# A change to a kernel

A Trainium2 kernel in Tile. Each change is traced through the code before it is run; then its result is given, and at the end why.

## The inputs

From the reference program:

~~~python
D_MODEL = 1024
BATCH = 1
SEQ = 128
DEPTH = 2
DEC_BATCH = 1
DEC_SEQ = 256
PAST_LEN = 128
GRID_W = 64
N_MIXERS = 2
N_S5_LAYERS = (DEPTH + 1) // 2
N_LRU_LAYERS = DEPTH // 2
S5_GROUP = 16
S5_GROUPS = D_MODEL // S5_GROUP
S5_STATE = 64
LRU_WIDTH = D_MODEL
LRU_BLOCKS = 16
LRU_BLOCK = LRU_WIDTH // LRU_BLOCKS
LRU_C = 8.0
CONV_W = 4
CONV_LEFT = 2
D_FF = 2816
ALPHA = (2.0 * DEPTH) ** 0.25
BETA = (8.0 * DEPTH) ** -0.25
LN_EPS = 1e-5
F32 = jnp.float32
kernel_name = "hybrid_s5_rglru_macaron_diffusion_step"
~~~

The reference program's inputs, by name, type and shape:

~~~text
x_prompt: float32 [1, 128, 1024]
x_sample: float32 [1, 256, 1024]
c: float32 [1, 1024]
state_s5: float32 [1, 1, 2, 2, 64, 64]
state_lru: float32 [1, 1, 2, 1024]
c_ctx: float32 [1024]
ada_w: float32 [2, 1024, 9216]
ada_b: float32 [2, 9216]
ln_g: float32 [2, 3, 1024]
ln_b: float32 [2, 3, 1024]
ffn_w_up: float32 [2, 2, 1024, 5632]
ffn_w_down: float32 [2, 2, 2816, 1024]
s5_w_in: float32 [1, 1024, 1024]
s5_a_re: float32 [1, 2, 64, 64]
s5_a_im: float32 [1, 2, 64, 64]
s5_log_dt: float32 [1, 2, 64]
s5_b_re: float32 [1, 64, 64, 16]
s5_b_im: float32 [1, 64, 64, 16]
s5_c_re: float32 [1, 64, 16, 64]
s5_c_im: float32 [1, 64, 16, 64]
s5_d: float32 [1, 1024]
s5_w_glu: float32 [1, 1024, 2048]
lru_w_in: float32 [1, 1024, 2048]
lru_conv_w: float32 [1, 4, 1024]
lru_conv_b: float32 [1, 1024]
lru_w_a: float32 [1, 2, 16, 64, 64]
lru_b_a: float32 [1, 2, 1024]
lru_w_x: float32 [1, 2, 16, 64, 64]
lru_b_x: float32 [1, 2, 1024]
lru_lambda: float32 [1, 2, 1024]
lru_w_out: float32 [1, 1024, 1024]
~~~

## The kernel

This version passes the check below. Parts that the changes do not touch are left out, as marked.

~~~python
from contextlib import ExitStack
import numpy as np
import concourse.bass as bass
from concourse import mybir
F32 = mybir.dt.float32
F32R = mybir.dt.float32r
I32 = mybir.dt.int32
ET = mybir.EngineType
AF = mybir.ActivationFunctionType
OP = mybir.AluOpType
PSUM = bass.MemoryType.PSUM
DRAM = bass.MemoryType.DRAM
D = 1024
NP, NS = 128, 256
N = NP + NS
KT = 8
FT = 22
ALPHA = 4.0 ** 0.25
EPS = 1e-5
Q = 8
NC_ = 49
ADA_BUFS = 3
ADA_VEC = [(0, 2, 2)] + [(1, s, kind) for s in range(3) for kind in range(3)]
NX = N + 4
CP = 64
LAG = 22
OSV = 1, 1, 1, 1, 0, 0, 0, 0
PRO = 3
AHEAD = 7
SK = 0
ADAS = 4, 2
STG = 5
COLS = ((0, NP, 0), (NP, N, 1))
def vw(t, off, dims, p0=0, np_=None):
    ps, n = t.ap[0]
    n = n if np_ is None else np_
    return bass.AP(t.tensor, t.offset + p0 * ps + off, [[ps, n]] + [list(d) for d in dims])
def backbone(ctx, tc, a, o):
    nc = tc.nc
    V, S, G, PE = nc.vector, nc.scalar, nc.gpsimd, nc.tensor
    def pool(name, bufs=1, **k):
        return ctx.enter_context(tc.tile_pool(name=name, bufs=bufs, **k))
    def phase(st, name, side="left"):
        return st.enter_context(tc.tile_pool(name=name, bufs=1, side=side, reuse_waits="tile"))
# ... lines 45 to 56 left out
    def psum():
        return mmp.tile([128, 512], F32, name="mm", tag="mm")
    def psaux():
        return aux.tile([128, 512], F32, name="aux", tag="aux")
    def wtile():
        return scr.tile([128, N], F32, name="w", tag="w", bufs=4)
    cond = const.tile([128, KT, 38], F32, name="cond")
    G.memset(cond, 0.0)
    cs = sml.tile([128, KT, 2], F32, name="cs", tag="gs")
    nc.sync.dma_start(cs, a["cond"])
    mod = {}
    for l in range(2):
        for s in range(3):
            mod[l, s] = const.tile([128, 3, KT, 2], F32, name=f"mod{l}{s}")
    def ada_chunks():
        for l in range(2):
            for s in range(3):
                groups = [[(0, tp), (1, tp)] for tp in range(4)] if (l, s) == (0, 0) else \
                    [[(kind, tp) for tp in range(4)] for kind in (0, 1)]
                for group in groups + [[(2, tp) for tp in range(4)]]:
                    if (l, s, group[0][0]) in ADA_VEC:
                        vec_todo.extend((l, s, group[0][0], t) for t in range(KT))
                        continue
                    for j in range(len(group)):
                        for kh in range(2):
                            yield l, s, group, j, kh
# ... lines 83 to 90 left out
    def ada_room(pool, bufs):
        assert not any(x[2] for x in ada_loaded)
        ada_extra[:] = pool, bufs, 0
    def ada_load(cap=99, q=nc.gpsimd):
        while ada_todo and len(ada_loaded) < min(cap, ADA_BUFS + ada_extra[1]):
            extra = ada_extra[2] < ada_extra[1]
            pool = ada_extra[0] if extra else adp
            w = pool.tile([128, 4, 256], F32, name="adaw", tag="adaw", bufs=ada_extra[1] if extra else ADA_BUFS)
            ada_extra[2] += extra
            c = ada_todo.pop(0)
            l, s, group, j, kh = c
            kind, tp = group[j]
            q.dma_start(w, a["ada_w"][l, s, kind * 4 + tp, kh])
            ada_loaded.append((c, w, extra))
    def ada_fill(n=1, load=True, bank=psaux, flush=True):
        for _ in range(n):
# ... lines 107 to 120 left out
            if kh == 1:
                if j == 0:
                    ada_acc[1] = evp.tile([128, 256], F32, name="adae", tag="adae")
# ... lines 124 to 128 left out
    def vec_pool():
        st = ExitStack()
        vec[3] = vp = phase(st, "vec")
        vec[:2] = vp.tile([128, 2, D], F32, name="cb"), adp.tile([128, 512], mybir.dt.bfloat16, name="dump", tag="adaw", bufs=ADA_BUFS)
        nc.sync.dma_start(vec[0], bass.AP(a["condr"].tensor, 0, [[0, 128], [1, 2 * D]]))
        S.activation(vec[0], vec[0], AF.Silu)
        return st
    def ada_vec():
# ... lines 137 to 141 left out
        if t == 0:
            vec[2] = vec[3].tile([128, KT, 2, 2], F32, name="part", tag="part")
# ... lines 144 to 149 left out
        if t == KT - 1:
# ... lines 151 to 153 left out
            ada_done.update((l, s, kind, tp) for tp in range(4))
    def ada_flush(bank=psaux):
        while ada_pend:
            l, s, group, ev = ada_pend.pop(0)
            ps = bank()
            n = len(group)
            for c in range(2):
                PE.matmul(ps[:, 8 * c:8 * c + 8], ev[:, 128 * c:128 * c + 128], sel, start=True, stop=True)
            t = lambda k, tp: k * 8 + tp * 2
            t0, dt = t(*group[0]), t(*group[1]) - t(*group[0])
            V.tensor_tensor(vw(mod[l, s], 2 * t0, [[2, 2], [2 * dt, n], [1, 2]]), vw(ps, 0, [[8, 2], [2, n], [1, 2]]),
                            vw(ada_b, (l * 3 + s) * 24 + t0, [[1, 2], [dt, n], [0, 2]]), op=OP.add)
            ada_done.update((l, s, *x) for x in group)
    def ada_need(l, s, kinds=(0, 1, 2), tps=range(4), flush=True):
        while True:
            need = [x for x in ((l, s, k, t) for k in kinds for t in tps) if x not in ada_done]
            if not need or not flush and ada_pend:
                return
            if need[0][:3] in ADA_VEC:
                ada_vec()
            elif any((l, s, *x) in need for p in ada_pend for x in p[2] if p[:2] == (l, s)) or not ada_loaded:
                ada_flush()
            else:
                ada_fill(load=ada_extra[0] is None)
                if ada_extra[0] is not None:
                    ada_load(len(ada_loaded) + len(ada_todo) - 48, q=nc.sync)
    def load_const(name):
        t = const.tile(list(a[name].shape), F32, name="c_" + name)
        nc.sync.dma_start(t, a[name])
        return t
# ... lines 184 to 190 left out
    r = act.tile([128, KT, N], F32, name="r")
    def load_x(*ks):
        for k in ks:
            nc.sync.dma_start(r[:, k, :], a["x"][k])
    load_x(0, 1)
    zero = const.tile([1, 32], F32R, name="zero")
    G.memset(zero.bitcast(F32), 0.0)
    omean = const.tile([128, 1], F32, name="omean")
    G.memset(omean, 1.0 / D)
    hh = act.tile([128, KT, 392], F32R, name="hh")
    hl = act.tile([128, KT, 392], F32R, name="hl")
    lag = const.tile([128, 6, KT], F32, name="lag")
    lab = const.tile([128, 6, KT], F32, name="lab")
    def fetched(src, n):
        raw = rawp.tile([128, 1024], F32, name="raw", tag="raw")
        nc.sync.dma_start(raw[:, :n], src)
        return raw
    def split_raw(raw, n, E=S):
        hi = hip.tile([128, 1024], F32R, name="hi", tag="hi")
        lo = lop.tile([128, 1024], F32R, name="lo", tag="lo")
        if E is S:
            S.activation(hi[:, :n], raw[:, :n], AF.Copy)
        else:
            E.tensor_copy(hi[:, :n], raw[:, :n])
        V.tensor_tensor(lo[:, :n], raw[:, :n], hi[:, :n], op=OP.subtract)
        return hi, lo
    def stream(src, n):
        return split_raw(fetched(src, n), n)
    def mm3(ps, w, c, xh, xl, start, stop):
        hi, lo = w
        PE.matmul(ps, hi[:, c:c + 128], xh, start=start, stop=False)
        PE.matmul(ps, hi[:, c:c + 128], xl, start=False, stop=False)
        PE.matmul(ps, lo[:, c:c + 128], xh, start=False, stop=stop)
    def load_pairs(srcs):
        return [[stream(src[:, kh * 1024:kh * 1024 + 1024], 1024) for src in srcs] for kh in range(2)]
    def pairs(w, n, xh, xl, at={}):
        ps = [(psum(), psum()) for _ in w[0]]
        for k in range(KT):
            if k in at:
                at[k]()
            for i, t in enumerate(w[k // 4]):
                if (k, i) in at:
                    at[k, i]()
                for ag in range(2):
                    mm3(ps[i][ag][:, :n], t, k % 4 * 256 + ag * 128, xh[:, k, :n], xl[:, k, :n], k == 0, k == KT - 1)
        return ps
    def load_singles(srcs):
        return [stream(src, 1024) for src in srcs]
    def singles(w, n, xh, xl, at={}):
        ps = [psum() for _ in w]
        for k in range(KT):
            if k in at:
                at[k]()
            for i, t in enumerate(w):
                mm3(ps[i][:, :n], t, k * 128, xh[:, k, :n], xl[:, k, :n], k == 0, k == KT - 1)
        return ps
    def params(i, t0=0, t1=KT, out=None):
        m = mod[divmod(i, 3)]
        if out is None:
            out = (sml.tile([128, KT, 2], F32, name="gs", tag="gs"), sml.tile([128, KT, 2], F32, name="bs", tag="bs"))
# ... lines 251 to 260 left out
    def split_act(src, k, n):
        S.activation(hh[:, k, :n], src, AF.Copy)
        V.tensor_tensor(hl[:, k, :n], src, hh[:, k, :n], op=OP.subtract)
    def modulate(k, gs, bs):
        h = wtile()
        for c0, c1, g in COLS:
            S.activation(h[:, c0:c1], r[:, k, c0:c1], AF.Identity, bias=bs[:, k, g:g + 1], scale=gs[:, k, g:g + 1])
        split_act(h, k, N)
    class Norm:
        def __init__(self, i):
            self.i = i
            self.sums = (scr.tile([128, N], F32, name="sum1", tag="sum1", bufs=1),
                         scr.tile([128, N], F32, name="sum2", tag="sum2", bufs=1))
            self.last = []
            self.st = ExitStack()
            if i < 5:
# ... lines 277 to 279 left out
                self.ph = pp.tile([128, KT, NX], F32R, name="ph")
                self.pl = pp.tile([128, KT, NX], F32R, name="pl")
# ... lines 282 to 285 left out
        def add(self, m):
# ... lines 287 to 290 left out
            else:
                sq = wtile()
                S.activation(sq, r[:, m, :], AF.Square)
                if self.i == 5 and m == KT - 1:
                    self.last = [(r[:, m, :], sq)]
                    return
                V.tensor_tensor(s1, s1, r[:, m, :], op=OP.add)
                V.tensor_tensor(s2, s2, sq, op=OP.add)
            if self.i < 5:
                w = wtile()
                for c0, c1, g in COLS:
                    S.activation(w[:, c0:c1], r[:, m, c0:c1], AF.Copy, scale=self.gs[:, m, g:g + 1])
                S.activation(self.ph[:, m, :N], w, AF.Copy)
                V.tensor_tensor(self.pl[:, m, :N], w, self.ph[:, m, :N], op=OP.subtract)
        def pre(self, load, group, srcs, n, then, early):
            srcs = [srcs[j:j + n] for j in range(0, len(srcs), n)]
            w, ps = [load(srcs[0])], []
            for j in range(len(srcs)):
                if j + 1 < len(srcs):
                    w.append(load(srcs[j + 1]))
                ps = ps + group(w[j], NX, self.ph, self.pl, {0: {4: self.stats}, 1: {4: self.spread}}.get(j, {}))
            nxt = load(then)
            early(ps)
            self.rest()
            return ps, nxt
        def stats(self):
            st = psaux()
            terms = [self.sums, *self.last]
            PE.matmul(st[:, 0:6], vw(zero, 0, [[0, 128]]), zero[:, 0:6], start=True, stop=False)
            for e, t in enumerate(terms):
                for j in range(2):
                    for c in range(3):
                        PE.matmul(st[:, j * 3 + c:j * 3 + c + 1], t[j][:, 128 * c:128 * c + 128], omean,
                                  start=False, stop=e == len(terms) - 1 and (j, c) == (1, 2))
            t = lambda n, w=3: sml.tile([128, w], F32, name=n, tag=n)
            mv, t3, nv, yn = t("mv", 6), t("t3"), t("nv"), t("yn", 6)
            y3, nm = yn[:, 0:3], yn[:, 3:6]
            E = V if self.i == 5 else G
# ... lines 329 to 334 left out
            for _ in range(3):
                E.tensor_tensor(t3, y3, y3, op=OP.mult)
                E.tensor_tensor(t3, t3, nv, op=OP.mult)
                if E is V:
                    V.scalar_tensor_tensor(y3, t3, 1.5, y3, op0=OP.add, op1=OP.mult)
                    continue
# ... lines 341 to 344 left out
            hi, lo = (sml.tile([128, 6], F32R, name=n, tag=n) for n in ("sthi", "stlo"))
# ... lines 346 to 348 left out
        def spread(self):
            self.rs = scr.tile([128, N], F32, name="rs", tag="rs", bufs=1)
            self.ms = scr.tile([128, N], F32, name="ms", tag="ms", bufs=1)
            for j, dst in enumerate((self.rs, self.ms)):
                ps = psaux()
                for c in range(3):
                    for e, v in enumerate(self.stat):
                        PE.matmul(ps[:, c * 128:c * 128 + 128], vw(v, 3 * j + c, [[0, 128]]), identr,
                                  start=e == 0, stop=e == 1)
                S.activation(dst, ps[:, :N], AF.Copy)
        def rest(self):
            i = self.i
            for k in range(KT):
                V.tensor_tensor(r[:, k, :], r[:, k, :], self.rs, op=OP.mult)
                V.tensor_tensor(r[:, k, :], r[:, k, :], self.ms, op=OP.add)
                modulate(k, self.gs, self.bs)
                G.tensor_scalar(r[:, k, :], r[:, k, :], lag[:, i, k:k + 1], lab[:, i, k:k + 1],
                                op0=OP.mult, op1=OP.add)
        def final(self):
            i = self.i
            on = {k: G if k in (2, 5) else V for k in range(KT)}
            scale = lambda k: on[k].tensor_tensor(r[:, k, :], r[:, k, :], self.rs, op=OP.mult)
            with tc.manual_schedule(engines={ET.DVE, ET.Activation, ET.Pool}):
                scale(0)
                scale(2)
                scale(1)
                for k in (0, 1, 3, 2, 4, 6, 5, 7):
                    if k > 2:
                        scale(k)
                    on[k].tensor_tensor(r[:, k, :], r[:, k, :], self.ms, op=OP.add)
                    S.activation(r[:, k, :], r[:, k, :], AF.Identity, bias=ln_b[:, i, k:k + 1],
                                 scale=ln_g[:, i, k:k + 1])
                    nc.sync.dma_start(o["y"][k], r[:, k, :])
        def apply(self, ps):
            gw = sml.tile([128, 4], F32, name="gw", tag="gw", bufs=4)
            V.tensor_copy(gw, ps[:, N:NX])
            t = wtile()
            V.tensor_tensor(t, ps[:, :N], self.rs, op=OP.mult)
            for c0, c1, g in COLS:
                V.scalar_tensor_tensor(t[:, c0:c1], self.ms[:, c0:c1], gw[:, g:g + 1], t[:, c0:c1],
                                       op0=OP.mult, op1=OP.add)
            return t, (gw[:, 2:3], gw[:, 3:4])
        def close(self):
            self.st.close()
    def ffn(i, splits, prev, side, before_last=None, first=None):
# ... lines 394 to 396 left out
        gate = sml.tile([128, KT, 2], F32, name="gate", tag="gate")
        nf0 = sum(splits[:1])
        zs = []
        def finish(z):
            zh = zp.tile([128, N], F32R, name="zh", tag="zh", bufs=max(splits))
            zl = zp.tile([128, N], F32R, name="zl", tag="zl", bufs=max(splits))
            S.activation(zh, z, AF.Copy)
            V.tensor_tensor(zl, z, zh, op=OP.subtract)
            zs.append((zh, zl))
        def evac(pa, pg):
            sl = scr.tile([128, N], F32, name="sl", tag="sl")
            z = wtile()
            S.activation(sl, pg[:, :N], AF.Silu)
            V.tensor_tensor(z, sl, pa[:, :N], op=OP.mult)
            finish(z)
        def evac_pre(pa, pg):
            sl = scr.tile([128, N], F32, name="sl", tag="sl")
            tg, bg = prev.apply(pg)
            ta, ba = prev.apply(pa)
            for c0, c1, g in COLS:
                S.activation(sl[:, c0:c1], tg[:, c0:c1], AF.Silu, bias=bg[g])
            for c0, c1, g in COLS:
                V.scalar_tensor_tensor(ta[:, c0:c1], ta[:, c0:c1], ba[g], sl[:, c0:c1], op0=OP.add, op1=OP.mult)
            finish(ta)
        with ExitStack() as st:
            f0 = 0
            up = lambda f: a["up"][l, s, f]
            for si, nf in enumerate(splits):
                zs.clear()
                f = f0
                if si == 0:
                    if prev is None:
                        f = 3
                        pss = first(lambda kh: [stream(up(j)[:, kh * 1024:kh * 1024 + 1024], 1024) for j in range(f)])
# ... lines 431 to 433 left out
                    else:
                        zp = phase(st, f"z{i}")
                        f = 3
                        pss, w = prev.pre(load_pairs, pairs, [up(j) for j in range(f)], 1, [up(f)],
                                          lambda pss: evac_pre(*pss[0]))
                        for ps in pss[1:]:
                            evac_pre(*ps)
                        prev.close()
                        evac(*pairs(w, N, hh, hl)[0])
                        f += 1
                while f < f0 + nf:
                    w = load_pairs([up(f)])
                    if not ada_loaded:
                        ada_load(q=nc.sync)
                    evac(*pairs(w, N, hh, hl, {k: side for k in (0, 2, 4, 6)[:SK if i and f + 1 == f0 + nf else 4]})[0])
                    f += 1
                if si == 0:
                    ada_need(l, s3)
                    G.tensor_scalar(gate, mod[l, s3][:, 2], 0.5, None, op0=OP.mult)
                if si == last:
                    if before_last is not None:
                        before_last()
                    norm = Norm(i)
                for m in range(KT):
                    ps = psum()
                    ws = [stream(a["down"][l, s, m, :, (f0 + k0) * 128:(f0 + min(k0 + 8, nf)) * 128],
                                 (min(k0 + 8, nf) - k0) * 128) for k0 in range(0, nf, 8)]
# ... lines 461 to 464 left out
                    for c0, c1, g in COLS:
                        V.scalar_tensor_tensor(r[:, m, c0:c1], ps[:, c0:c1], gate[:, m, g:g + 1], r[:, m, c0:c1],
                                               op0=OP.mult, op1=OP.add)
                    if si == last:
                        norm.add(m)
                f0 += nf
        return norm
    etd = dram.tile([16, 128, 1024], F32, name="etd")
    gd = dram.tile([16, 128, 1024], F32, name="gd")
    kd = dram.tile([2048, 240], F32, name="kd")
    td = dram.tile([128, 64, 128], F32, name="td")
    ud = dram.tile([KT, Q, 16, 8, NC_], F32, name="ud")
    yd = dram.tile([KT, Q, 16, 8, NC_], F32, name="yd")
    a8 = const.tile([128, 2, 2, 64], F32, name="a8")
    PI2 = (1.5703125, 4.837512969970703125e-4, 7.54978995489188e-8)
    MAGIC = 12582912.0
    def vexp(out, x, k, p):
        V.tensor_scalar(x, x, -87.0, 88.0, op0=OP.max, op1=OP.min)
        V.tensor_scalar(k, x, 1.4426950408889634, MAGIC, op0=OP.mult, op1=OP.add)
        V.tensor_scalar(k, k, MAGIC, None, op0=OP.subtract)
# ... lines 485 to 490 left out
        V.tensor_tensor(p, p, x, op=OP.mult)
        V.tensor_tensor(p, p, x, op=OP.mult)
        V.tensor_tensor(p, p, x, op=OP.add)
        V.tensor_scalar(p, p, 1.0, None, op0=OP.add)
        V.tensor_scalar(k, k, MAGIC + 127.0, None, op0=OP.add)
        V.tensor_scalar(k.bitcast(I32), k.bitcast(I32), 23, None, op0=OP.logical_shift_left)
        V.tensor_tensor(out, p, k, op=OP.mult)
    def s5_tables(gp_):
        par = gp_.tile([128, 192], F32, name="s5par")
        nc.sync.dma_start(par, a["s5a"])
        dsk = gp_.tile([128, 16], F32, name="s5dsk")
        nc.sync.dma_start(dsk, a["s5d"])
        mask = gp_.tile([128, 16], F32, name="s5mask")
        nc.sync.dma_start(mask, a["s5mask"])
        are, aim, ldt = par[:, 0:64], par[:, 64:128], par[:, 128:192]
        dt, mag, ang, kq, rr, z, sn, cs, t0, t1 = [gp_.tile([128, 64], F32, name=f"s5t{j}") for j in range(10)]
        vexp(dt, ldt, t0, t1)
        V.tensor_tensor(z, dt, are, op=OP.mult)
        vexp(mag, z, t0, t1)
        V.tensor_tensor(ang, dt, aim, op=OP.mult)
        yield
        V.tensor_scalar(t0, ang, 2.0 / np.pi, MAGIC, op0=OP.mult, op1=OP.add)
        V.tensor_scalar(kq, t0, MAGIC, None, op0=OP.subtract)
# ... lines 514 to 516 left out
        V.tensor_tensor(z, rr, rr, op=OP.mult)
        V.tensor_scalar(t0, z, -1.9515295891e-4, 8.3321608736e-3, op0=OP.mult, op1=OP.add)
        V.tensor_tensor(t0, t0, z, op=OP.mult)
        V.scalar_tensor_tensor(t0, t0, -1.6666654611e-1, z, op0=OP.add, op1=OP.mult)
        V.tensor_tensor(t0, t0, rr, op=OP.mult)
        V.tensor_tensor(sn, t0, rr, op=OP.add)
        V.tensor_scalar(t0, z, 2.443315711809948e-5, -1.388731625493765e-3, op0=OP.mult, op1=OP.add)
        V.tensor_tensor(t0, t0, z, op=OP.mult)
        V.scalar_tensor_tensor(t0, t0, 4.166664568298827e-2, z, op0=OP.add, op1=OP.mult)
        V.tensor_tensor(t0, t0, z, op=OP.mult)
        V.scalar_tensor_tensor(t0, z, -0.5, t0, op0=OP.mult, op1=OP.add)
        V.tensor_scalar(cs, t0, 1.0, None, op0=OP.add)
        V.tensor_scalar(t0, kq, 0.25, -0.375, op0=OP.mult, op1=OP.add)
        V.tensor_scalar(t0, t0, MAGIC, None, op0=OP.add)
        V.tensor_scalar(t0, t0, MAGIC, None, op0=OP.subtract)
        V.scalar_tensor_tensor(kq, t0, -4.0, kq, op0=OP.mult, op1=OP.add)
        V.tensor_scalar(t0, kq, 2.0, None, op0=OP.is_equal)
        V.tensor_scalar(t1, kq, 0.0, None, op0=OP.is_equal)
        V.tensor_tensor(t1, t1, t0, op=OP.subtract)
        V.tensor_scalar(t0, kq, 3.0, None, op0=OP.is_equal)
        V.tensor_scalar(ang, kq, 1.0, None, op0=OP.is_equal)
        V.tensor_tensor(ang, ang, t0, op=OP.subtract)
        V.tensor_tensor(rr, sn, t1, op=OP.mult)
        V.tensor_tensor(z, cs, ang, op=OP.mult)
        V.tensor_tensor(rr, rr, z, op=OP.add)
        V.tensor_tensor(z, cs, t1, op=OP.mult)
        V.tensor_tensor(t0, sn, ang, op=OP.mult)
        V.tensor_tensor(z, z, t0, op=OP.subtract)
        pw = gp_.tile([128, 2, 9, 64], F32, name="s5pw", tag="gch", bufs=2)
# ... lines 546 to 550 left out
        tp = gp_.tile([128, 2, 640], F32, name="s5tp")
        tq = gp_.tile([128, 640], F32, name="s5tq")
        def cmul(outr, outi, ar, ai, br, bi, dims):
            p = [vw(tp, j * 640, dims) for j in range(2)]
            V.tensor_tensor(p[0], ar, br, op=OP.mult)
            V.tensor_tensor(p[1], ai, bi, op=OP.mult)
            V.tensor_tensor(outr, p[0], p[1], op=OP.subtract)
            V.tensor_tensor(p[0], ar, bi, op=OP.mult)
            V.tensor_tensor(p[1], ai, br, op=OP.mult)
            V.tensor_tensor(outi, p[0], p[1], op=OP.add)
        for h in (1, 2, 4):
            P = lambda ri, e: vw(pw, ri * 576 + e * 64, [[64, h], [1, 64]])
            B = lambda ri: vw(pw, ri * 576 + h * 64, [[0, h], [1, 64]])
            cmul(P(0, h + 1), P(1, h + 1), P(0, 1), P(1, 1), B(0), B(1), [[64, h], [1, 64]])
        V.tensor_tensor(t0, are, are, op=OP.mult)
        V.tensor_tensor(t1, aim, aim, op=OP.mult)
        V.tensor_tensor(t0, t0, t1, op=OP.add)
# ... lines 568 to 570 left out
        V.tensor_tensor(t0, mag, are, op=OP.mult)
        V.tensor_tensor(t1, ang, aim, op=OP.mult)
        V.tensor_tensor(t0, t0, t1, op=OP.add)
        V.tensor_tensor(sn, t0, dt, op=OP.mult)
        V.tensor_tensor(t0, ang, are, op=OP.mult)
        V.tensor_tensor(t1, mag, aim, op=OP.mult)
        V.tensor_tensor(t0, t0, t1, op=OP.subtract)
        V.tensor_tensor(cs, t0, dt, op=OP.mult)
# ... lines 579 to 582 left out
        pe = gp_.tile([128, 2, 8, 64], F32, name="s5pe")
        pg = gp_.tile([128, 2, 10, 64], F32, name="s5pg")
# ... lines 585 to 592 left out
        def build_e(ch):
            g0 = ch * 4
            bc = gp_.tile([128, 4, 64], F32, name="s5bc", tag="bc", bufs=2)
            nc.sync.dma_start(bc, a["s5bc"][ch])
            ncr = gp_.tile([128, 64], F32, name="s5ncr", tag="ncr")
            V.tensor_scalar(ncr, bc[:, 2, :], -1.0, None, op0=OP.mult)
            bb = gp_.tile([128, 2, 80], F32, name="s5bb", tag="bb", bufs=2)
# ... lines 600 to 604 left out
            E = gp_.tile([128, 4, 2, 128], F32, name="s5E", tag="ech")
# ... lines 606 to 610 left out
        def build_g(ch, bc, ncr):
            g0 = ch * 4
            Gt = gp_.tile([128, 4, 2, 160], F32, name="s5G", tag="gch", bufs=2)
# ... lines 614 to 626 left out
        def store_e(ch, E):
            eo = gp_.tile([128, 1024], F32, name="s5eo", tag="eo")
            for j in range(2):
                pt = psum()
                for b in range(4):
                    PE.transpose(pt[:, b * 128:b * 128 + 128], E[:, j * 2 + b // 2, b % 2, :], ident)
                S.activation(eo[:, j * 512:j * 512 + 512], pt, AF.Copy)
                yield
            nc.gpsimd.dma_start(etd[ch], eo)
        def taps(ch, bb, Gt):
            kx = (psum(), psum())
            for ri in range(2):
                for d in range(2):
                    for q in range(4):
                        PE.matmul(kx[d][32 * q:32 * q + 32, 0:128], bb[64 * d:64 * d + 64, ri, q * 16:q * 16 + 32],
                                  Gt[64 * d:64 * d + 64, q, ri, 32 * d:32 * d + 128],
                                  start=ri == 0, stop=ri == 1, tile_position=(64 * d, 32 * q))
            ks = gp_.tile([128, 240], F32, name="s5ks", tag="ks")
            S.activation(ks[:, 0:128], kx[1][:, 0:128], AF.Copy)
            S.activation(ks[:, 128:240], kx[0][:, 16:128], AF.Copy)
            V.tensor_tensor(ks[:, 112:128], ks[:, 112:128], kx[0][:, 0:16], op=OP.add)
            V.scalar_tensor_tensor(ks[:, 112:128], mask, dsk[:, ch:ch + 1], ks[:, 112:128], op0=OP.mult, op1=OP.add)
            nc.gpsimd.dma_start(kd[ch * 128:ch * 128 + 128], ks)
# ... lines 650 to 671 left out
        def side():
            c[0] += 1
            if gen[0] is None and c[0] > slots:
                return
            if c[1] < n and (c[0] * n >= (c[1] + 1) * slots or c[1] < soon and c[0] % 2 == 0):
                c[1] += 1
                (ada_vec if c[1] <= nvec else ada_fill)()
            elif gen[0] is not None:
                with tc.high_priority(offset=-120):
                    next(gen[0], None)
# ... lines 682 to 684 left out
    def s5(i, prev):
        l, s3 = divmod(i, 3)
        with ExitStack() as st:
            sa = phase(st, "s5a")
            Ut = sa.tile([128, 64 * NC_ + 16], F32, name="s5U")
            G.memset(Ut[:, 64 * NC_:], 0.0)
            U = Ut[:, :64 * NC_].rearrange("p (g c) -> p g c", c=NC_)
            ucols = lambda g, w=CP: Ut[:, g * NC_:g * NC_ + w]
            def stage():
                return sa.tile([128, Q, NC_], F32, name="s5stg", tag="stg", bufs=STG)
# ... lines 695 to 697 left out
            def proj(ms, ps, pre):
                for m, p in zip(ms, ps):
# ... lines 700 to 708 left out
                    if pre:
                        S.activation(stg[:, :, 17:49], ins, AF.Identity, bias=b[1])
                    else:
                        S.activation(stg[:, :, 17:49], ins, AF.Copy)
                    nc.scalar.dma_start(by_channel(ud, m), stg)
            def place(ms):
                for m in ms:
                    nc.gpsimd.dma_start(U[:, m * 8:m * 8 + 8, :].rearrange("p g c -> p (g c)"), by_place(ud, m))
            ps, nxt = prev.pre(load_singles, singles, [sin(j) for j in range(6)], 2, [sin(6), sin(7)],
                               lambda ps: proj(range(3), ps, True))
            proj((3,), ps[3:4], True)
            prev.close()
            with ExitStack() as st2:
                sp = phase(st2, "s5b")
                init = sp.tile([128, 128], F32, name="s5init")
                nc.gpsimd.dma_start(init, a["s5s0"])
                sb = sp.tile([128, 50, 2, 64], F32, name="s5sb")
                G.memset(sb[:, 0], 0.0)
                def on_act(o, i):
                    S.activation(o, i, AF.Copy)
                def inputs(b):
                    if b < 4:
                        et = early[b]
                    else:
                        et = rawp.tile([128, 1024], F32, name="raw", tag="raw")
                        nc.sync.dma_start(et, etd[b])
                    px = psum()
                    for g in range(4):
                        for ri in range(2):
# ... lines 738 to 747 left out
                def steps(E, g0, n):
                    for k in range(32):
                        f0, ns = (k, 2) if k < 16 else (17 + k, 1)
                        av = lambda j: vw(a8, j * 128 + g0, [[0, ns], [64, 2], [1, n]])
                        sv = lambda o, d: vw(sb, f0 * 128 + g0 + o, [[17 * 128, ns], [d, 2], [1, n]])
                        new = wtile if E is V else (lambda: sp.tile([128, 4 * n], F32, name="s5p", tag="p", bufs=2))
                        p1, p2 = (vw(new(), 0, [[2 * n, ns], [n, 2], [1, n]]) for _ in range(2))
                        yield E.tensor_tensor(p1, av(0), sv(0, 64), op=OP.mult)
                        yield E.tensor_tensor(p2, av(1), sv(64, -64), op=OP.mult)
                        yield E.tensor_tensor(sv(128, 64), sv(128, 64), p1, op=OP.add)
                        yield E.tensor_tensor(sv(128, 64), sv(128, 64), p2, op=OP.add)
                al = {}
                def al_tiles():
                    for m in range(8):
                        p_, tag = ((hip, "hi"), (lop, "lo"))[m % 2]
                        al[m] = p_.tile([128, 1024], F32R, name="al", tag=tag).bitcast(F32)
                def align(copy, m, c0, n, s0, dr, d):
                    copy(vw(al[m], c0, [[1, n], [8 * NC_, 2], [NC_, 8]], 64 * d, 64),
                         vw(sb, s0 * 128 + m * 8, [[128 * dr, n], [64, 2], [1, 8]], 64 * d, 64))
                def twice(py, g, n):
                    return vw(py, g * NC_, [[512 - CP - g * NC_, 2], [1, n]])
                def direct(m):
                    py = psum() if m < 6 else psaux()
                    tt = rawp.tile([128, 1024], F32, name="raw", tag="raw")
                    nc.sync.dma_start(tt.rearrange("p (g c) -> p g c", c=128), td[:, m * 8:m * 8 + 8, :])
                    PE.matmul(py, vw(zero, 0, [[0, 128]]), vw(zero, 0, [[0, 512]]), start=True, stop=False)
                    for g in range(8):
                        PE.matmul(twice(py, g, NC_), tt[:, g * 128:g * 128 + 128],
                                  vw(Ut, (m * 8 + g) * NC_, [[0, 2], [1, NC_]]), start=False, stop=False)
                    return py
                def outputs(m, py, gt):
                    for g in range(8):
                        for ri in range(2):
                            c0 = ((g % 4) * 2 + ri) * 128
                            PE.matmul(twice(py, g, NC_), gt[g // 4][:, c0:c0 + 128],
                                      vw(al[m], (ri * 8 + g) * NC_, [[0, 2], [1, NC_]]), start=False,
                                      stop=g == 7 and ri == 1)
                    Y = sp.tile([128, 8, NC_], F32, name="s5Y", tag="Y", bufs=3)
                    S.activation(Y, vw(py, 0, [[NC_, 8], [1, NC_]]), AF.Gelu_apprx_tanh)
                    nc.scalar.dma_start(by_place(yd, m), Y.rearrange("p g c -> p (g c)"))
                def fetch(m):
                    yc = stage()
                    nc.sync.dma_start(yc, by_channel(yd, m))
                    return yc.rearrange("p t c -> p (t c)")
                with tc.manual_schedule(engines={ET.Pool}):
# ... lines 793 to 797 left out
                    with tc.manual_schedule(engines={ET.DVE, ET.Activation, ET.SP}):
                        py, yc = {}, {}
                        def first_part(m):
                            align(on_act, m, 0, 34, 0, 1, 0)
                            align(on_act, m, 0, 16, 15, -1, 1)
                        def second_part(m):
                            copy = on_act if m < 3 else V.tensor_copy
                            align(copy, m, 34, 15, 34, 1, 0)
                            align(copy, m, 16, 33, 49, -1, 1)
                        def split(m, e):
                            if e == 0:
                                S.activation(hh[:, m, :392], yc[m], AF.Copy)
                            else:
                                V.tensor_tensor(hl[:, m, :392], yc[m], hh[:, m, :392], op=OP.subtract)
# ... lines 812 to 814 left out
                            for _, g0, n in blocks:
                                if b * 4 + 4 == g0 + n:
                                    part = lambda t, o: vw(t, o + g0, [[64, 2], [1, n]])
                                    on_act(part(sb, 17 * 128), part(init, 0))
                        for m in range(8):
                            py[m] = direct(m)
                        ada_room(early[4], 4)
                        ada_load(6, nc.sync)
                        first, second, third = (steps(*x) for x in blocks)
                        for j in range(128 + 4 * LAG):
                            if j < 128:
                                next(first)
                            if j >= 4 * LAG:
# ... lines 828 to 835 left out
                        for part, m in ((f, 0), (f, 1), (f, 2), (s_, 0), (s_, 1), (y, 0), (s_, 2), (f, 3), (f, 4), (y, 1),
                                        (s_, 3), (y, 2), (f, 5), (s_, 4), (y, 3), (f, 6), (f, 7), (s_, 5), (y, 4),
                                        (s_, 6), (y, 5), (s_, 7), (y, 6), (y, 7)):
                            part(m)
                            if part is y:
                                ws += [fetched(x, 1024) for x in ahead[:2]]
                                ahead = ahead[2:]
                                for k in (m,) if m < 0 else (m - 1,) if m < 7 else (6, 7):
                                    if k >= 0 and k not in yc:
                                        yc[k] = fetch(k)
                                if m > 2:
                                    split(m - 3, 0)
                                    split(m - 3, 1)
                                for j in {5: (0,), 6: (1, 2)}.get(m, ()):
                                    glu_w.append(split_raw(ws[16 + j], 1024))
                                if m in (2, 3):
                                    ada_fill(ADAS[m - 2], False, psum, False)
                        nc.gpsimd.dma_start(o["s5"], sb[:, 16])
                        for j, m in ((3, 5), (4, 6), (5, 7)):
# ... lines 855 to 861 left out
        with ExitStack() as st:
            sg_ = phase(st, "s5g")
            norm = None
            def evac(m, pa, pg):
                sg = sg_.tile([128, 392], F32, name="sg", tag="sg", bufs=2)
                S.activation(sg, pg[:, :392], AF.Sigmoid)
                V.tensor_tensor(sg, sg, pa[:, :392], op=OP.mult)
                for c0, cn, k0, g in ((0, 16, 0, 0), (128, 32, 17, 1)):
                    rv = vw(r, m * N + c0, [[Q, cn], [1, Q]])
                    V.scalar_tensor_tensor(rv, vw(sg, k0, [[1, cn], [NC_, Q]]), gate[:, m, g:g + 1], rv,
                                           op0=OP.mult, op1=OP.add)
            side = beside(8 + 4 * 2, 0)
            for m0, n, ks in ((0, 3, range(8)), (3, 1, (0, 2, 4, 6)), (4, 1, (0, 2, 4, 6)), (5, 1, ()), (6, 1, ()), (7, 1, ())):
                if m0 == 0:
                    w = [glu_w[:3], glu_w[3:]]
                else:
                    w = load_pairs([a["s5glu"][m0 + j] for j in range(n)])
                pss = pairs(w, 392, hh, hl, {k: side for k in ks})
                if m0 == 0:
                    ada_need(l, s3)
                if m0 == 4:
                    norm = Norm(i)
                for j, ps in enumerate(pss):
                    evac(m0 + j, *ps)
                for m in {4: (0, 1, 2), 5: (3, 4), 6: (5, 6), 7: (7,)}.get(m0, ()):
                    norm.add(m)
        return norm
    lrp = {}
    lst = ExitStack()
    def lru_params():
        lp = phase(lst, "lrup", side="right")
        par = lp.tile([128, 4, 2, KT], F32, name="lpar")
        nc.sync.dma_start(par, a["lrupar"])
        cw = lp.tile([128, 5, KT], F32, name="lcw")
        nc.sync.dma_start(cw, a["lruconv"])
        lam = par[:, 0]
        t = [lp.tile([128, 2, KT], F32, name=f"lt{j}") for j in range(4)]
        s4, n8 = lp.tile([128, 2, KT], F32, name="ls4"), lp.tile([128, 2, KT], F32, name="ln8")
        V.tensor_scalar(t[0], lam, -1.0, None, op0=OP.mult)
        V.tensor_tensor(t[1], lam, t[0], op=OP.min)
        vexp(t[1], t[1], t[2], t[3])
        V.tensor_scalar(t[2], t[1], 2.0, None, op0=OP.add)
        V.reciprocal(t[2], t[2])
        V.tensor_tensor(t[1], t[1], t[2], op=OP.mult)
        V.tensor_tensor(t[2], t[1], t[1], op=OP.mult)
# ... lines 907 to 910 left out
        V.tensor_tensor(t[3], t[3], t[1], op=OP.mult)
        V.tensor_scalar(t[0], t[0], 0.0, None, op0=OP.max)
        V.scalar_tensor_tensor(t[0], t[3], 2.0, t[0], op0=OP.mult, op1=OP.add)
        V.tensor_scalar(s4, t[0], 4.0, None, op0=OP.mult)
        V.tensor_scalar(n8, t[0], -8.0, None, op0=OP.mult)
        lrp.update(par=par, cw=cw, s4=s4, n8=n8)
    def lru(i, prev):
# ... lines 918 to 922 left out
        xc = la.tile([128, KT, N], F32, name="lxc")
        gt = la.tile([128, KT, N], F32, name="lgt")
        fin = la.tile([128, 2, KT], F32, name="lfin")
        lin = lambda m: a["lruin"][m // 2, :, (m % 2) * 1024:(m % 2) * 1024 + 1024]
        lout = lambda m: a["lruout"][m // 2, :, (m % 2) * 1024:(m % 2) * 1024 + 1024]
        def conv(m, t, b=None):
            if b is not None:
                for c0, c1, g in COLS:
                    S.activation(t[:, c0:c1], t[:, c0:c1], AF.Identity, bias=b[g])
            S.activation(xc[:, m], t[:, :N], AF.Identity, bias=cw[:, 4, m:m + 1], scale=cw[:, 2, m:m + 1])
        def taps(m, t):
            x = xc[:, m]
            for k in (0, 1, 3):
                for c0, c1, _ in COLS:
                    lo, hi = c0 + max(0, 2 - k), c1 - max(0, k - 2)
                    V.scalar_tensor_tensor(x[:, lo:hi], t[:, lo + k - 2:hi + k - 2], cw[:, k, m:m + 1], x[:, lo:hi],
                                           op0=OP.mult, op1=OP.add)
        R, GI, W, LW = {}, {}, {}, {}
        def gate_weights(m):
            LW[m] = rawp.tile([128, 2, 2, 2, 128], F32, name="raw", tag="raw")
            nc.sync.dma_start(LW[m], a["lruw"][m])
        def gates(mm):
            for d in range(2):
                R[mm, d] = lb.tile([128, N], F32, name="lR", tag="lR", bufs=11)
                GI[mm, d] = lb.tile([128, N], F32, name="lG", tag="lG", bufs=11)
                for ax, (dst, bias) in enumerate(((R[mm, d], ba), (GI[mm, d], bx))):
                    ps = psum()
                    PE.matmul(ps[:, :N], LW[mm // 2][:, mm % 2, d, ax, :], xc[:, mm], start=True, stop=True)
                    S.activation(dst, ps[:, :N], AF.Sigmoid, bias=bias[:, d, mm:mm + 1])
            for d in range(2):
                G.tensor_tensor(GI[mm, d], GI[mm, d], xc[:, mm], op=OP.mult)
        def decay(mm):
            for d in range(2):
                W[mm, d] = lb.tile([128, N], F32, name="lW", tag="lW", bufs=5) if d else xc[:, mm]
                A = R[mm, d]
                S.activation(W[mm, d], A, AF.Tanh, scale=s4[:, d, mm:mm + 1])
            for d in range(2):
                A = R[mm, d]
                S.activation(A, A, AF.Exp, scale=n8[:, d, mm:mm + 1])
        def root(mm):
            for d in range(2):
                S.activation(W[mm, d], W[mm, d], AF.Sqrt)
        def scan(mm):
            w, A, B = ([x[mm, d] for d in range(2)] for x in (W, R, GI))
            for d in range(2):
                V.scalar_tensor_tensor(w[d], A[d], 1.0, w[d], op0=OP.add, op1=OP.mult)
            for d in range(2):
                V.tensor_tensor(B[d], B[d], w[d], op=OP.mult)
            for c0, c1, g in COLS:
                for d in range(2):
                    h = h0[:, d, mm:mm + 1] if g else 0.0
                    q = (lambda x: x[:, c0:c1]) if d == 0 else (lambda x: vw(x, c1 - 1, [[-1, c1 - c0]]))
                    V.tensor_tensor_scan(q(w[d]), q(A[d]), q(B[d]), h, op0=OP.mult, op1=OP.add)
            for d in range(2):
                e = NP - 1 if d == 0 else 0
                G.tensor_copy(fin[:, d, mm:mm + 1], w[d][:, e:e + 1])
            V.tensor_tensor(w[0], w[0], w[1], op=OP.add)
            V.tensor_tensor(gt[:, mm, :], gt[:, mm, :], w[0], op=OP.mult)
        def out_split(mm):
            if OSV[mm]:
                V.tensor_copy(hh[:, mm, :N], gt[:, mm, :])
                V.tensor_tensor(hl[:, mm, :N], gt[:, mm, :], hh[:, mm, :N], op=OP.subtract)
            else:
                split_act(gt[:, mm, :], mm, N)
        def gelu(m0, ps):
            for j, p in enumerate(ps):
                S.activation(gt[:, m0 - 8 + j, :], p[:, :N], AF.Gelu_apprx_tanh)
        def two(raws, E=G):
            return [split_raw(x, 1024, E) for x in raws]
        ps, w = prev.pre(load_singles, singles, [lin(j) for j in range(4)], 2, [lin(j) for j in range(4, 8)],
                          lambda ps: None)
        raw = lambda m: fetched(lin(m) if m < 16 else lout(m - 16), 1024)
        prod = lambda w: singles(w, N, hh, hl)
        with tc.manual_schedule(engines={ET.DVE, ET.Activation}):
            ps45 = prod(w[:2])
            gate_weights(0)
            gate_weights(1)
            r8 = [raw(8), raw(9)]
            x = {j: prev.apply(ps[j]) for j in range(2)}
            conv(0, *x[0])
            conv(1, *x[1])
            taps(0, x[0][0])
            x[2] = prev.apply(ps[2])
            taps(1, x[1][0])
            conv(2, *x[2])
            ps67 = prod(w[2:])
            w8 = two(r8)
            r10 = [raw(10)]
            x[3] = prev.apply(ps[3])
            conv(3, *x[3])
            taps(2, x[2][0])
            taps(3, x[3][0])
            prev.close()
            lb = phase(st, "lrub")
            r10.append(raw(11))
            for j in range(2):
                conv(4 + j, ps45[j])
            for j in range(2):
                taps(4 + j, ps45[j])
            gelu(8, prod(w8))
            for j in range(2):
                conv(6 + j, ps67[j])
            w10 = two(r10)
            gates(0)
            gates(1)
            for j in range(2):
                taps(6 + j, ps67[j])
            gate_weights(2)
            r12 = [raw(12), raw(13)]
            p10 = prod(w10)
            w12 = two(r12)
            decay(0)
            decay(1)
            root(0)
            root(1)
            for mm in (2, 3, 4):
                gates(mm)
            scan(0)
            scan(1)
            r14 = [raw(14), raw(15)]
            r16 = [raw(16)]
            gate_weights(3)
            p12 = prod(w12)
            w14 = two(r14)
            p14 = prod(w14)
            w16 = two(r16, V)
            for mm in (2, 3, 4):
                decay(mm)
            for mm in (2, 3, 4):
                root(mm)
            gelu(10, p10)
            gelu(12, p12)
            out_split(0)
            out_split(1)
            gates(5)
            gates(6)
            scan(2)
            gates(7)
            r16 = [raw(j) for j in range(17, 20)]
            scan(3)
            w16 += two(r16[:2], V)
            out_split(2)
            scan(4)
            for mm in (5, 6, 7):
                decay(mm)
            for mm in (5, 6, 7):
                root(mm)
            gelu(14, p14)
            out_split(3)
            w16 += two(r16[2:])
            out_split(4)
            for mm in (5, 6, 7):
                scan(mm)
                out_split(mm)
        nc.sync.dma_start(o["lru"], fin)
        st.close()
        lst.close()
        gate = mod[l, s3][:, 2]
        ada_need(l, s3)
        norm = None
        ws = [w16, load_singles([lout(4)])]
        for m0, n in ((0, 4), (4, 1), (5, 1), (6, 1), (7, 1)):
            psm = singles(ws.pop(0), N, hh, hl)
            if m0 + n < 7:
                ws.append(load_singles([lout(m0 + n + 1)]))
            if norm is None:
                norm = Norm(i)
            for j, ps in enumerate(psm):
# ... lines 1091 to 1097 left out
    def gen_done():
        for _ in gen[0]:
            pass
        gen[0] = None
        gst.close()
        ep = phase(est, "s5e", side="right")
        for b in range(4):
            early.append(ep.tile([128, 1024], F32, name="s5e", tag="adaw", bufs=4))
            nc.sync.dma_start(early[b], etd[b])
        early.append(ep)
    out = [None]
    def enter(tp, part=None):
        if part != 1:
            for k in (2 * tp, 2 * tp + 1):
                v = r[:, k, NP:N].rearrange("p (a b) -> p a b", b=64)
                pos = vw(posr, k * 4, [[1, 4], [0, 64]]) if k < 4 else vw(posc[0], (k - 4) * 64, [[0, 4], [1, 64]])
                V.tensor_tensor(v, v, pos, op=OP.add)
            ada_need(0, 0, (0, 1), (tp,), part is None)
        if part == 0:
            return
# ... lines 1118 to 1122 left out
    def first(load):
# ... lines 1124 to 1134 left out
        ps = pairs(w, N, hh, hl, at)
        eye = scr.tile([128, N], F32, name="eye", tag="rs", bufs=1)[:, :128]
# ... lines 1137 to 1143 left out
    identr = const.tile([128, 128], F32R, name="ident")
    ident = identr.bitcast(F32)
    ln_g = const.tile([128, 6, KT], F32, name="c_ln_g")
    ln_b = const.tile([128, 6, KT], F32, name="c_ln_b")
    with tc.manual_schedule(engines={ET.PE}):
        gen[0] = s5_tables(phase(gst, "s5gen", side="right"))
        norm = ffn(0, (8, 7, 7), None, beside(125, 42, 9), gen_done, first)
        V.tensor_scalar(lag, ln_g, ALPHA, None, op0=OP.mult)
        V.tensor_scalar(lab, ln_b, ALPHA, None, op0=OP.mult)
        norm = s5(1, norm)
        with vec_pool():
# ... lines 1155 to 1162 left out
def _layout(inp):
    f = lambda k: np.asarray(inp[k])
    A = {}
# ... lines 1166 to 1188 left out
    A["down"] = f("ffn_w_down").reshape(2, 2, FT, 128, KT, 128).transpose(0, 1, 4, 3, 2, 5).reshape(2, 2, KT, 128, FT * 128)
    two = lambda w, n: w.reshape(KT, 128, n, 2, 128).transpose(2, 1, 3, 0, 4).reshape(n, 128, 2048)
    A["s5in"] = two(f("s5_w_in")[0].reshape(D, KT, 8, 16).swapaxes(2, 3), 4)
    A["s5glu"] = f("s5_w_glu")[0].reshape(KT, 8, 16, 2 * D).swapaxes(1, 2).reshape(KT, 128, 2, KT, 128).transpose(3, 1, 0, 2, 4).reshape(KT, 128, 2048)
# ... lines 1193 to 1219 left out
_OUTS = {"y": (KT, 128, N), "s5": (128, 2, 64), "lru": (128, 2, KT)}
def kernel(**inputs):
# ... lines 1222 to 1226 left out
    a = {k[3:]: nc.dram_tensor(k, v.shape, F32, kind="ExternalInput").ap() for k, v in arrays.items()}
    o = {k: nc.dram_tensor("out_" + k, s, F32, kind="ExternalOutput").ap() for k, s in _OUTS.items()}
# ... lines 1229 to 1239 left out
~~~

## The check

Each version is built for the chip and then run in the instruction-level simulator with its race detector on. The run must end, and the outputs must be finite and agree with the reference within bounds. A version can fail by a data race, a semaphore race, a deadlock, NaN or inf, wrong values, a read of memory that it has not written, or a refusal by the build. The simulator fills memory that was never written with NaN and refuses most reads of bytes that still belong to an earlier tile. Tile gives a tile its slot at its first write; tiles of one tag take their slots in the order in which the code first writes them, while other ready work may be reordered; a deadlock over slots is found when the kernel is built.

## Change 1, to the kernel above

~~~diff
--- before.py
+++ after.py
@@ -357,13 +357,14 @@
                                   start=e == 0, stop=e == 1)
                 S.activation(dst, ps[:, :N], AF.Copy)
         def rest(self):
-            i = self.i
             for k in range(KT):
                 V.tensor_tensor(r[:, k, :], r[:, k, :], self.rs, op=OP.mult)
                 V.tensor_tensor(r[:, k, :], r[:, k, :], self.ms, op=OP.add)
                 modulate(k, self.gs, self.bs)
-                G.tensor_scalar(r[:, k, :], r[:, k, :], lag[:, i, k:k + 1], lab[:, i, k:k + 1],
-                                op0=OP.mult, op1=OP.add)
+        def carry(self, ks):
+            for k in ks:
+                S.activation(r[:, k, :], r[:, k, :], AF.Identity, bias=lab[:, self.i, k:k + 1],
+                             scale=lag[:, self.i, k:k + 1])
         def final(self):
             i = self.i
             on = {k: G if k in (2, 5) else V for k in range(KT)}
@@ -446,6 +447,8 @@
                     if not ada_loaded:
                         ada_load(q=nc.sync)
                     evac(*pairs(w, N, hh, hl, {k: side for k in (0, 2, 4, 6)[:SK if i and f + 1 == f0 + nf else 4]})[0])
+                    if prev is not None and si == 0:
+                        prev.carry((f - 4,) if f < 10 else (6, 7))
                     f += 1
                 if si == 0:
                     ada_need(l, s3)
@@ -818,6 +821,7 @@
                                     on_act(part(sb, 17 * 128), part(init, 0))
                         for m in range(8):
                             py[m] = direct(m)
+                        prev.carry(range(KT))
                         ada_room(early[4], 4)
                         ada_load(6, nc.sync)
                         first, second, third = (steps(*x) for x in blocks)
@@ -941,12 +945,12 @@
         def gate_weights(m):
             LW[m] = rawp.tile([128, 2, 2, 2, 128], F32, name="raw", tag="raw")
             nc.sync.dma_start(LW[m], a["lruw"][m])
-        def gates(mm):
+        def gates(mm, bank=psum):
             for d in range(2):
                 R[mm, d] = lb.tile([128, N], F32, name="lR", tag="lR", bufs=11)
                 GI[mm, d] = lb.tile([128, N], F32, name="lG", tag="lG", bufs=11)
                 for ax, (dst, bias) in enumerate(((R[mm, d], ba), (GI[mm, d], bx))):
-                    ps = psum()
+                    ps = bank()
                     PE.matmul(ps[:, :N], LW[mm // 2][:, mm % 2, d, ax, :], xc[:, mm], start=True, stop=True)
                     S.activation(dst, ps[:, :N], AF.Sigmoid, bias=bias[:, d, mm:mm + 1])
             for d in range(2):
@@ -1010,33 +1014,34 @@
             r10 = [raw(10)]
             x[3] = prev.apply(ps[3])
             conv(3, *x[3])
-            taps(2, x[2][0])
-            taps(3, x[3][0])
             prev.close()
             lb = phase(st, "lrub")
             r10.append(raw(11))
             for j in range(2):
                 conv(4 + j, ps45[j])
+            gates(0, psaux)
+            gates(1, psaux)
+            for j in range(2, 4):
+                taps(j, x[j][0])
             for j in range(2):
                 taps(4 + j, ps45[j])
-            gelu(8, prod(w8))
+            p8 = prod(w8)
             for j in range(2):
                 conv(6 + j, ps67[j])
             w10 = two(r10)
-            gates(0)
-            gates(1)
+            decay(0)
+            decay(1)
+            root(0)
+            root(1)
             for j in range(2):
                 taps(6 + j, ps67[j])
             gate_weights(2)
             r12 = [raw(12), raw(13)]
             p10 = prod(w10)
+            gelu(8, p8)
             w12 = two(r12)
-            decay(0)
-            decay(1)
-            root(0)
-            root(1)
             for mm in (2, 3, 4):
-                gates(mm)
+                gates(mm, psaux)
             scan(0)
             scan(1)
             r14 = [raw(14), raw(15)]
@@ -1044,36 +1049,38 @@
             gate_weights(3)
             p12 = prod(w12)
             w14 = two(r14)
-            p14 = prod(w14)
-            w16 = two(r16, V)
             for mm in (2, 3, 4):
                 decay(mm)
             for mm in (2, 3, 4):
                 root(mm)
+            w16 = two(r16, V)
+            scan(2)
             gelu(10, p10)
             gelu(12, p12)
-            out_split(0)
-            out_split(1)
-            gates(5)
-            gates(6)
-            scan(2)
-            gates(7)
             r16 = [raw(j) for j in range(17, 20)]
+            gates(5, psaux)
+            gates(6, psaux)
             scan(3)
-            w16 += two(r16[:2], V)
-            out_split(2)
+            gates(7, psaux)
+            p14 = prod(w14)
             scan(4)
+            w16 += two(r16[:2])
             for mm in (5, 6, 7):
                 decay(mm)
             for mm in (5, 6, 7):
                 root(mm)
-            gelu(14, p14)
+            out_split(0)
+            out_split(1)
+            out_split(2)
             out_split(3)
             w16 += two(r16[2:])
+            gelu(14, p14)
+            prev.carry(range(4))
             out_split(4)
             for mm in (5, 6, 7):
                 scan(mm)
                 out_split(mm)
+                prev.carry({5: (4, 5), 6: (6, 7)}.get(mm, ()))
         nc.sync.dma_start(o["lru"], fin)
         st.close()
         lst.close()
~~~

### Trace

1. The diff hunk by hunk.
 - `rest`: the Pool op `G.tensor_scalar(r...lag...lab)` goes. A new `carry(ks)` does the same affine on ScalarE, in place on `r[:, k, :]`.
 - `ffn`: in the first split, `prev.carry((f - 4,) if f < 10 else (6, 7))` after each `evac` of the `while` loop.
 - `s5`: `prev.carry(range(KT))` after the eight `direct(m)`.
 - `gates(mm, bank=psum)`: the bank becomes a parameter.
 - `lru`, first hunk: `taps(2)` and `taps(3)` move later; `gates(0)` and `gates(1)` go to `psaux`; the `decay` and `root` of 0 and 1 move up; `gelu(8, p8)` moves after `p10`.
 - `lru`, second hunk: `p14`, `w16`, `scan(2)`, the gates 5 to 7, the `out_split` calls and the `gelu` calls are reordered, and `carry` calls are added. Touched, among others: tags mm, aux, w, raw, hi, lo, lR, lG, lW, and the tiles `xc`, `gt`, `hh`, `hl`, `r`.

2. Is `carry` a legal and equal operation? `S.activation(..., AF.Identity, bias=lab[...], scale=lag[...])` computes scale * in + bias, as the Trainium skill's ScalarE page gives it, with [128,1] pointers. `lag` and `lab` are fp32 consts in SBUF, written by VectorE after `ffn(0)` and before any `prev` exists. `self.i` is the same index that `rest` used. The value is the same up to rounding.

3. Does every k get exactly one carry before the residual is added? In `s5`, `range(KT)` covers 0 to 7, and `r` is next written in the GLU `evac`, later. In `lru`, `carry(range(4))`, then mm=5 gives (4, 5) and mm=6 gives (6, 7), while mm=7 gives (). All eight are carried before `singles(ws.pop(0), ...)`. In `ffn`, f starts the loop at 4: f=4 gives 0, f=9 gives 5, f=10 gives (6, 7). That is right exactly when the first split holds 11 tiles. The splits of the later `ffn` calls are in lines left out, and 11 + 11 would make FT=22; this cannot be closed from the print.

4. Does `carry` destroy an `r` that `modulate` still needs? `rest` reads `r[:, k]` in `modulate` earlier in the code, and the carry comes later on the same tile, so the write-after-read is tracked. Nothing printed reads `r` between `rest` and its carry.

5. PSUM in `lru`. The tag mm seems to have six slots (`direct` uses `psum() if m < 6 else psaux()`), though the pool lines are left out. ps0 to ps3 and ps45 fill six. ps67 takes the slots of ps0 and ps1 after `apply(0)` and `apply(1)`. p8 takes those of ps2 and ps3, p10 those of ps45 after `taps(5)`, p12 those of ps67 after `taps(7)`, and p14 those of p8 after `gelu(8, p8)`. Each release stands earlier in the VectorE or ScalarE order than anything that needs the new tile. The aux tiles are each drained by the sigmoid right after the matmul, so the gates cannot block on themselves.

6. The moved taps: `x[2][0]` and `x[3][0]` are "w" tiles, bufs=4, and x0 to x3 are four. No `wtile()` stands between `apply(ps[3])` and the taps, so no slot is short. `gates(0)` and `gates(1)` read `xc[:, 0]` and `xc[:, 1]`, whose taps are already issued. `gates(2)` and `gates(3)` come after `taps(j, x[j][0])`.

7. `decay(mm)` writes `xc[:, mm]` for d=0. `decay(0)` now stands before `taps(6..7)`, but those touch columns 6 and 7, and column 0's readers (the gate matmuls and the Pool product) stand before it.

8. Rings in `lb`: lR and lG have 11 slots. Gates 0 to 4 take 10. Gate 5 needs one release, gate 6 two more, gate 7 two more, five in all. Scans 0 and 1 give four and scan 2 gives two, all ahead in the VectorE order. lW has 5: decays 0 to 4 fill it, and decays 5 to 7 need scans 0 to 2. No cycle appears.

9. `out_split(0)` writes `hh[:, 0]`, which `prod(w14)` reads. In the new order `p14 = prod(w14)` stands before all `out_split` calls, so the write waits for those matmuls. That holds.

10. Who writes `gt[:, mm]` before each scan? `scan(mm)` ends in `V.tensor_tensor(gt[:, mm, :], gt[:, mm, :], w[0], op=OP.mult)`. `gelu(m0, ps)` writes `gt[:, m0 - 8 + j, :]`: `gelu(8)` columns 0 and 1, `gelu(10)` columns 2 and 3, `gelu(12)` columns 4 and 5, `gelu(14)` columns 6 and 7.
 - scan 0 and scan 1: `gelu(8, p8)` stands before `gates(mm, psaux)` and before the scans. Covered.
 - scan 2: the new text reads `w16 = two(r16, V)`, `scan(2)`, `gelu(10, p10)`. The scan stands before the only writer of column 2. Before the change, `gelu(10, p10)` and `gelu(12, p12)` came before `scan(2)`.
 - scan 3 and scan 4: after `gelu(10)` and `gelu(12)`. Covered.
 - scans 5 to 7: `gelu(12)` and `gelu(14, p14)` are both before them. Covered.

11. Can another line fill column 2 first, or can the scheduler turn the pair round? `gt = la.tile([128, KT, N], ...)` is fresh in `lru`, and the printed writers are `gelu` and the scan itself. Dependencies follow code order, so the later `gelu` is a write after the scan's read and write of column 2 and must wait for it. VectorE and ScalarE are also under `manual_schedule`. So on every schedule the VectorE multiply reads 384 columns of `gt[:, 2]` that this tile has never written: either unwritten bytes or bytes of an earlier tile.

12. What follows if that read were let through? `gelu(10, p10)` then overwrites column 2 with the plain gelu, so the scan's factor is lost and `y` would be wrong through `out_split(2)`. That comes later than the read itself.

13. Weighing. The forecast is that the run stops or is flagged at the multiply at the end of `scan(2)`, a read of `gt[:, 2, :]` before `gelu(10, p10)` has written it. This is certain on every schedule. The wrong values of step 12 and the unseen split sizes of step 3 rank behind it, and no build refusal or deadlock was found in the printed lines.

Verdict before the run: it reads memory that it has not written, or goes out of bounds (chance of passing: 3 in 100).

### Result

The version read memory that it had not written, or went out of bounds.

~~~text
RuntimeError: Attempt to read data for sbuf tensor lgt_12201 (id: 1772) accessed memory that's potentially conflicting with
  - zh_11301 (line 402, 
~~~

## Trying a fix

Step 10 found this fault. The lgt tile in the message is `gt`; `scan(2)` reads column 2 before `gelu(10, p10)` writes it. The bytes still belong to zh_11301, allocated at line 402; the message is cut after that. The gelu must come first.

~~~diff
--- before.py
+++ after.py
@@ -1055,6 +1055,6 @@
                 root(mm)
             w16 = two(r16, V)
+            gelu(10, p10)
             scan(2)
-            gelu(10, p10)
             gelu(12, p12)
             r16 = [raw(j) for j in range(17, 20)]
~~~

Column 2 is now written before the multiply reads it; every other scan already follows its gelu. VectorE keeps its order and waits for a ScalarE gelu that needs only `p10`, whose banks are free after `taps(5)`. The gates 5 to 7 still find the lR and lG slots freed by scans 0 to 2. The left-out split sizes behind the `carry` in `ffn`, and the unseen raw, hi and lo slot counts, remain the main risk. Chance of passing: 87 in 100.

The patched version passed the check.

The run confirms that `scan(2)` had to follow `gelu(10, p10)`; the patched version was not run on a chip. The patch cures the order and keeps the rest of the change. It gives up only the multiply's freedom from waiting for that gelu; below `gelu(12, p12)` would also do. The forecast says the gelu "needs only `p10`"; under `manual_schedule` it also follows `root(4)` on ScalarE. The forecast names left-out split sizes and slot counts as risks, not as the cause.

## Why change 1 failed

The deciding rule is the check's refusal of a read of bytes that still belong to an earlier tile. Tile takes dependencies from code order, so a read cannot wait for a writer that stands later. Before the change, `gelu(10, p10)` and `gelu(12, p12)` stood ahead of `scan(2)`, and that order protected column 2.

On a chip the outputs would be wrong (not run): the code multiplies stale data, then `gelu(10, p10)` overwrites column 2, so the scan's factor is lost.

The trace in hindsight. Step 10 decided it, by listing the gelu writer of each column before each scan, and step 11 fixed the order. The lost factor of step 12 is a consequence of the same misplacement, absent from the patched version. Recounted: lR and lG use 10 of 11 slots after gates 0 to 4, and gates 5 to 7 need five releases of each tag, which scans 0 to 2 supply with six; lW holds 5. Step 3 left the split sizes open because the later `ffn` calls are not printed; the patched version keeps the same `carry` calls, so its pass settles that doubt for the simulator. Step 5's six mm slots were inferred from `psum() if m < 6 else psaux()`, with the pool lines left out; the pass shows that the slots do not deadlock.

To carry over. When a hand-scheduled sequence is reordered, list the slices read by each call that moved or whose writer moved, and find, in the new code order, the call that fills each one. Here the index shift `m0 - 8 + j` hides that `gelu(10, p10)` feeds `scan(2)`.
